# A change to a kernel

A Trainium2 kernel in raw Bass for eight cores. Each change is traced through the code before it is run; then its result is given, and at the end why.

## The inputs

From the reference program:

~~~python
D_MODEL = 2048
BATCH = 2
SEQ = 4096
DEPTH = 1
ROPE_THETA = 500000.0
EPS = 1e-6
A_GROUPS = 8
A_GROUP_DIM = 128
A_WIDTH = A_GROUPS * A_GROUP_DIM
CHUNK = 128
B_HEADS = 8
B_KV_HEADS = 2
B_HEAD_DIM = 128
B_WIDTH = B_HEADS * B_HEAD_DIM
IDX_HEADS = 16
IDX_DIM = 64
TOPK_MAX = 256
Q_BLOCK = 128
M_HEADS = 4
M_HEAD_DIM = 256
M_WIDTH = M_HEADS * M_HEAD_DIM
MEM_LEN = 256
SPLIT_SIZES = (
    A_WIDTH, A_WIDTH, A_WIDTH,
    B_WIDTH, B_KV_HEADS * B_HEAD_DIM, B_KV_HEADS * B_HEAD_DIM,
    B_WIDTH,
    IDX_HEADS * IDX_DIM, IDX_DIM, IDX_HEADS,
    M_WIDTH, M_WIDTH,
    D_MODEL, D_MODEL, D_MODEL,
)
D_IN = sum(SPLIT_SIZES)
SPLIT_OFFSETS = tuple(int(o) for o in np.cumsum(SPLIT_SIZES)[:-1])
def setup_inputs(seed: int = 0) -> dict:
    key = jax.random.key(seed)
    ks = jax.random.split(key, 24)
    f32 = jnp.float32
    nrm = lambda k, shape, scale: jax.random.normal(k, shape, f32) * scale
    L = DEPTH
    return {
        'x': jax.random.normal(ks[0], (BATCH, SEQ, D_MODEL), f32),
        'mem': jax.random.normal(ks[1], (BATCH, MEM_LEN, D_MODEL), f32),
        'positions': jnp.arange(SEQ, dtype=jnp.int32)[None, :]
                     + jax.random.randint(ks[2], (BATCH, 1), 0, 1024, dtype=jnp.int32),
        'norm_gain': 1.0 + nrm(ks[3], (L, D_MODEL), 0.01),
        'w_in': nrm(ks[4], (L, D_MODEL, D_IN), D_MODEL ** -0.5),
        'gmlp_ln_gain': 1.0 + nrm(ks[5], (L, A_WIDTH), 0.01),
        'gmlp_ln_bias': nrm(ks[6], (L, A_WIDTH), 0.01),
        'spatial_w': nrm(ks[7], (L, A_GROUPS, CHUNK, CHUNK), CHUNK ** -0.5),
        'spatial_b': 1.0 + nrm(ks[8], (L, A_GROUPS, CHUNK), 0.1),
        'w_branch_a': nrm(ks[9], (L, A_WIDTH, D_MODEL), A_WIDTH ** -0.5),
        'q_norm_gain': 1.0 + nrm(ks[10], (L, B_HEAD_DIM), 0.01),
        'k_norm_gain': 1.0 + nrm(ks[11], (L, B_HEAD_DIM), 0.01),
        'idx_k_ln_gain': 1.0 + nrm(ks[12], (L, IDX_DIM), 0.01),
        'idx_k_ln_bias': nrm(ks[13], (L, IDX_DIM), 0.01),
        'w_branch_b': nrm(ks[14], (L, B_WIDTH, D_MODEL), B_WIDTH ** -0.5),
        'mem_norm_gain': 1.0 + nrm(ks[15], (L, D_MODEL), 0.01),
        'w_mem_kv': nrm(ks[16], (L, D_MODEL, 2 * M_WIDTH), D_MODEL ** -0.5),
        'mem_q_norm_gain': 1.0 + nrm(ks[17], (L, M_HEAD_DIM), 0.01),
        'mem_k_norm_gain': 1.0 + nrm(ks[18], (L, M_HEAD_DIM), 0.01),
        'w_branch_m': nrm(ks[19], (L, M_WIDTH, D_MODEL), M_WIDTH ** -0.5),
        'w_out': nrm(ks[20], (L, D_MODEL, D_MODEL), D_MODEL ** -0.5),
    }
~~~

## The kernel

This version passes the check below. Parts that the changes do not touch are left out, as marked.

~~~python
import numpy as np
import concourse.bass as bass
import concourse.mybir as mybir
from concourse.bass_utils import run_bass_kernel_spmd
F32 = mybir.dt.float32
BF16 = mybir.dt.bfloat16
I32 = mybir.dt.int32
AF = mybir.ActivationFunctionType
ALU = mybir.AluOpType
AX = mybir.AxisListType
D = 2048
SEQ = 4096
NB = 8
NOWN = NB * 128
# ... lines 15 to 31 left out
class Signal:
    def __init__(self, nc, name, table, counted, step=1):
        self.sem = nc.alloc_semaphore(name)
        self.table = table
# ... lines 36 to 38 left out
    def mark(self, *event):
        self.n += self.step
        self.table[event] = self.n
        return self.sem
    def at(self, *event):
        return self.sem, self.table[event] if self.counted else self.table.get(event, 1)
class Banks:
# ... lines 46 to 50 left out
    def take(self, name, drained, bank=None):
        if bank is None:
            bank = self.i % self.n
            self.i += 1
        before, self.tenant[bank] = self.tenant[bank], drained
        self.where[name] = bank
        return bank, before
    def of(self, name):
        return self.where.get(name, 0)
class Mem:
# ... lines 61 to 63 left out
    def tile(self, name, free, dtype):
        free = list(free)
        size = int(np.prod(free)) * (2 if dtype == BF16 else 4)
        off = self.top
        self.top += (size + 31) // 32 * 32
        assert self.top <= SBUF_HI, f"{name}: {self.top} > {SBUF_HI}"
        t = self.nc.alloc_sbuf_tensor_at(name, [128, int(np.prod(free))], dtype, offset=off)
        ap = t[:, :]
        if len(free) == 2:
            ap = ap.rearrange("p (a b) -> p a b", a=free[0], b=free[1])
        elif len(free) == 3:
            ap = ap.rearrange("p (a b c) -> p a b c", a=free[0], b=free[1], c=free[2])
        return ap
class Prog:
    def __init__(self, nc, table, where, counted):
        self.nc = nc
        self.table = table
        self.counted = counted
        self.banks = Banks(where)
        self.PE = self.counter("pe_done")
        self.ACT = self.counter("act_done")
        self.DVE = self.counter("dve_done")
        self.POOL = self.counter("pool_done")
# ... lines 87 to 94 left out
        self.CM = self.counter("mask_in", 16)
# ... lines 96 to 100 left out
    def counter(self, name, step=1):
        return Signal(self.nc, name, self.table.setdefault(name, {}), self.counted, step)
    def declare(self):
        def di(name, shape, dt=F32):
            return self.nc.dram_tensor(name, list(shape), dt, kind="ExternalInput").ap()
# ... lines 106 to 125 left out
        self.y = self.nc.dram_tensor("y", [NOWN, D], F32, kind="ExternalOutput").ap()
    def plan(self):
        m = self.m = Mem(self.nc)
        self.psum = self.nc.alloc_psum_tensor("ps", [128, 8, 512], F32)
        self.ident = m.tile("ident", [128], BF16)
        self.ones = m.tile("ones", [128], BF16)
# ... lines 132 to 134 left out
        self.iwf = m.tile("iwf", [NB, 16], F32)
        self.cmnegb = m.tile("cmnegb", [512], BF16)
# ... lines 137 to 140 left out
        self.Vt = m.tile("Vt", [32, 256], BF16)
# ... lines 142 to 145 left out
        self.BT = m.tile("BT", [8, NOWN], BF16)
# ... lines 147 to 152 left out
        self.Sb = [m.tile("S0", [SEQ], F32)]
        b1e_top = m.top
        self.diag = [m.tile(f"diag{i}", [16, 128], BF16) for i in range(2)]
        self.negmT = m.tile("negmT", [32, 128], BF16)
        self.Sb.append(m.tile("S1", [SEQ], F32))
        m.top = b1e_top
        self.zb = [m.tile(f"zb{i}", [512], BF16) for i in range(4)]
        m.top = wbase
        self.relu = [m.tile(f"relu{i}", [512], BF16) for i in range(4)]
        self.Pb = [m.tile(f"P{i}", [512], BF16) for i in range(4)]
# ... lines 163 to 168 stand in the diff
        self.x = [m.tile(f"x{i}", [D], F32) for i in range(4)]
        assert m.top == s_top
        m.top = bt_top
        self.hTt = [m.tile(f"hTt{i}", [16, 128], BF16) for i in range(3)]
        self.kn = [m.tile(f"kn{i}", [4, 256], BF16) for i in range(2)]
        assert m.top == wbase
        m.top = s_top
        xs_top = m.top
        self.xs = [m.tile(f"xs{i}", [D], BF16) for i in range(3)]
        self.gain = m.tile("gain", [D], F32)
# ... lines 179 to 222 left out
        self.vln = m.tile("vln", [NB, 1024], BF16)
# ... lines 224 to 246 left out
    def bank(self, b):
        return self.psum[:, b, :]
    def bank_bf(self, b):
        return self.psum[:, b, :].bitcast(BF16)
# ... lines 251 to 255 left out
    def act_rows(self, e, site, bufs, t, dst, dst_free=None):
# ... lines 257 to 264 left out
        e.activation(out=sm[:, 1:2], in_=sm[:, 0:1], func=AF.Sqrt, bias=self.col(C_EPS), scale=1.0 / D).then_inc(self.ACT.mark(site, "sd", t), 1)
# ... lines 266 to 268 left out
        pb = self.bank_bf(self.banks.of((site, "tr", t, 0)))
        e.activation(out=dst[:, 0:8, :], in_=pb.rearrange("p (c t) -> p c t", c=8), func=AF.Copy).then_inc(self.ACT.mark(site, "hT", t), 1)
    def dve_rows(self, e, site, bufs, t, dst, dst_free=None):
        sm = bufs["small"][t % 4]
        e.wait_ge(*self.ACT.at(site, "sd", t))
        e.reciprocal(out=sm[:, 2:3], in_=sm[:, 1:2]).then_inc(self.DVE.mark(site, "rstd", t), 1)
# ... lines 275 to 278 left out
        e.scalar_tensor_tensor(out=bufs["xs"][t % 2], in0=bufs["x"][t % 2], scalar=sm[:, 2:3], in1=bufs["g"], op0=ALU.mult, op1=ALU.mult).then_inc(self.DVE.mark(site, "xs", t), 1)
# ... lines 280 to 282 left out
        pb = self.bank_bf(self.banks.of((site, "tr", t, 1)))
        e.tensor_copy(out=dst[:, 8:16, :], in_=pb.rearrange("p (c t) -> p c t", c=8)).then_inc(self.DVE.mark(site, "hT", t), 1)
    def pe_rows(self, e, site, bufs, t):
        e.wait_ge(*self.DVE.at(site, "xs", t))
        for half in range(2):
# ... lines 288 to 290 left out
            pb = self.bank_bf(b)
# ... lines 292 to 295 left out
    def pe_proj(self, e, name, drained, lhs, rhs, n=512, kc=16):
        b, before = self.banks.take(name, drained)
# ... lines 298 to 307 left out
    def pool_const(self, e):
        e.memset(self.identf, 0.0).then_inc(self.POOL.mark("const", 0), 1)
        e.wait_ge(*self.POOL.at("const", 0))
        e.affine_select(out=self.identf, in_=self.identf, pattern=[[-1, 128]], compare_op=ALU.not_equal, fill=1.0, base=0, channel_multiplier=1).then_inc(self.POOL.mark("const", 1), 1)
    def sp_const(self, e):
        e.dma_start(out=self.rows, in_=self.rows_d).then_inc(self.CONST.mark("rows"), 16)
        e.dma_start(out=self.cols, in_=self.cols_d).then_inc(self.CONST.mark("cols"), 16)
        e.dma_start(out=self.pow2, in_=self.pow2_d).then_inc(self.CONST.mark("all"), 16)
    def dve_const(self, e):
        e.memset(self.ones, 1.0).then_inc(self.DVE.mark("const", 0), 1)
        e.wait_ge(*self.POOL.at("const", 1))
        e.tensor_copy(out=self.ident, in_=self.identf).then_inc(self.DVE.mark("const", "all"), 1)
# ... lines 320 to 340 left out
    def pe_tr(self, e, t):
        e.wait_ge(*self.DVE.at("k", "xs", t))
        for half in range(2):
# ... lines 344 to 346 left out
            pb = self.bank_bf(b)
# ... lines 348 to 367 left out
    def pe_ktr(self, e, g):
        b, before = self.banks.take(("k", "ktr", g), (self.DVE, "k", "kT", g))
# ... lines 370 to 372 left out
        pb = self.bank_bf(b)
# ... lines 374 to 377 left out
        b, before = self.banks.take(("k", "itr", g), (self.ACT, "k", "ikT", g))
# ... lines 379 to 381 left out
        pb = self.bank_bf(b)
# ... lines 383 to 394 left out
    def act_hT(self, e, t):
# ... lines 396 to 399 left out
        pb = self.bank_bf(self.banks.of(("k", "tr", t, 0)))
# ... lines 401 to 420 left out
    def act_ikT(self, e, g):
        e.wait_ge(*self.PE.at("k", "itr", g))
        pb = self.bank_bf(self.banks.of(("k", "itr", g)))
# ... lines 424 to 471 left out
        e.reciprocal(out=sm[:, 2:3], in_=sm[:, 1:2]).then_inc(self.DVE.mark("k", "rstd", t), 1)
# ... lines 473 to 476 left out
    def dve_hT(self, e, t):
# ... lines 478 to 481 left out
        pb = self.bank_bf(self.banks.of(("k", "tr", t, 1)))
# ... lines 483 to 492 left out
    def dve_keys(self, e, t):
# ... lines 494 to 497 left out
        e.reciprocal(out=ks[:, 5:8], in_=ks[:, 5:8]).then_inc(self.DVE.mark("k", "krs", t), 1)
        e.wait_ge(*self.DVE.at("k", "krs", t))
        if tt == 0 and g >= 2:
            e.wait_ge(*self.PE.at("k", "ktr", g - 2))
            e.wait_ge(*self.POOL.at("k", "ikd", g - 2))
        for h in range(2):
            e.scalar_tensor_tensor(out=self.kn[g % 2][:, tt, h * 128:(h + 1) * 128], in0=ps[:, h * 128:(h + 1) * 128], scalar=ks[:, 6 + h:7 + h], in1=self.row(R_GK), op0=ALU.mult, op1=ALU.mult).then_inc(self.DVE.mark("k", "kn", t, h), 1)
        e.tensor_scalar(out=self.ikc[g % 2][:, tt, :], in0=ps[:, 256:320], scalar1=ks[:, 0:1], scalar2=ks[:, 5:6], op0=ALU.subtract, op1=ALU.mult).then_inc(self.DVE.mark("k", "ikn", t), 1)
    def dve_kT(self, e, g):
        e.wait_ge(*self.PE.at("k", "ktr", g))
        pb = self.bank_bf(self.banks.of(("k", "ktr", g)))
        e.tensor_copy(out=self.kT[:, :, g * 512:(g + 1) * 512], in_=pb.rearrange("p (h s) -> p h s", h=2)).then_inc(self.DVE.mark("k", "kT", g), 1)
# ... lines 510 to 525 left out
    def pool_rope(self, e, ev, x1, x2, cos, sin, tmp, before):
        a, b, c, d = tmp
        if before is not None:
            e.wait_ge(*self.POOL.at(*before))
        e.tensor_tensor(out=a, in0=x1, in1=cos, op=ALU.mult).then_inc(self.POOL.mark(*ev, "r", 0), 1)
        e.tensor_tensor(out=b, in0=x2, in1=sin, op=ALU.mult).then_inc(self.POOL.mark(*ev, "r", 1), 1)
        e.tensor_tensor(out=c, in0=x2, in1=cos, op=ALU.mult).then_inc(self.POOL.mark(*ev, "r", 2), 1)
        e.tensor_tensor(out=d, in0=x1, in1=sin, op=ALU.mult).then_inc(self.POOL.mark(*ev, "r", 3), 1)
        e.wait_ge(*self.POOL.at(*ev, "r", 3))
        e.tensor_tensor(out=x1, in0=a, in1=b, op=ALU.subtract).then_inc(self.POOL.mark(*ev, "r", 4), 1)
        e.tensor_tensor(out=x2, in0=c, in1=d, op=ALU.add).then_inc(self.POOL.mark(*ev), 1)
    def pool_kv(self, e):
        e.wait_ge(*self.ACT.at("k", "trig", 1))
        e.wait_ge(*self.CONST.at("all"))
        for g in range(8):
# ... lines 541 to 543 left out
            e.tensor_tensor(out=ikc, in0=ikc, in1=self.row(R_GIK).unsqueeze(1).to_broadcast([128, 4, 64]), op=ALU.mult).then_inc(self.POOL.mark("k", "ikg", g), 1)
            e.wait_ge(*self.POOL.at("k", "ikg", g))
            e.tensor_tensor(out=ikc, in0=ikc, in1=self.row(R_BIK).unsqueeze(1).to_broadcast([128, 4, 64]), op=ALU.add).then_inc(self.POOL.mark("k", "ikb", g), 1)
            kn = self.kn[g % 2].rearrange("p t (h d) -> p t h d", h=2)
            cosk = self.cos24[:, ts, 0:16].unsqueeze(2).to_broadcast([128, 4, 2, 16])
            sink = self.sin24[:, ts, 0:16].unsqueeze(2).to_broadcast([128, 4, 2, 16])
# ... lines 550 to 553 left out
            e.wait_ge(*self.POOL.at("k", "irope", g))
            if g >= 1:
                e.wait_ge(*self.PE.at("k", "itr", g - 1))
            e.tensor_copy(out=self.ikd.rearrange("p t (y d) -> p t y d", y=2), in_=ikc.unsqueeze(2).to_broadcast([128, 4, 2, 64])).then_inc(self.POOL.mark("k", "ikd", g), 1)
# ... lines 558 to 576 left out
    def pe_qtr(self, e, u):
        b, before = self.banks.take(("q", "tr", u), (self.DVE, "q", "T", u) if u < 16 else (self.ACT, "q", "T", u))
        if before:
            e.wait_ge(*before[0].at(*before[1:]))
        e.wait_ge(*self.POOL.at("q", "rope", u))
        pb = self.bank_bf(b)
        for c in range(4):
            i = e.transpose(out=pb[:, c * 128:(c + 1) * 128], in_=self.qn[u % 4][:, c * 128:(c + 1) * 128], identity=self.ident)
        i.then_inc(self.PE.mark("q", "tr", u), 1)
    def act_q(self, e):
        for u in range(34):
            if u < 32:
                ch, i, qs = self.q_where(u)
                ps = self.bank(self.banks.of(("q", "raw", u)))
                e.wait_ge(*self.PE.at("q", "raw", u))
                if u < 16:
                    if u >= 4:
                        e.wait_ge(*self.PE.at("q", "tr", u - 4))
                    e.activation(out=self.qn[u % 4], in_=ps, func=AF.Copy).then_inc(self.ACT.mark("q", "n", u), 1)
                else:
# ... lines 597 to 599 left out
                    for h in range(4):
# ... lines 601 to 604 left out
                        e.activation(out=self.qsq, in_=ps[:, h * 128:(h + 1) * 128], func=AF.Square, scale=float(128 ** -0.5), accum_out=ss[:, h:h + 1]).then_inc(self.ACT.mark("q", "sq", u, h), 1)
                    e.wait_ge(*self.ACT.at("q", "sq", u, 3))
                    e.activation(out=ss[:, 4:8], in_=ss[:, 0:4], func=AF.Sqrt, bias=self.col(C_EPS), scale=1.0).then_inc(self.ACT.mark("q", "sd", u), 1)
# ... lines 608 to 611 left out
    def act_qT(self, e, u):
        ch, i, qs = self.q_where(u)
        e.wait_ge(*self.PE.at("q", "tr", u))
        pb = self.bank_bf(self.banks.of(("q", "tr", u)))
        e.activation(out=self.qT[:, 4 * (ch - 2):4 * (ch - 1), qs], in_=pb[:, 0:512].rearrange("p (c t) -> p c t", c=4), func=AF.Copy).then_inc(self.ACT.mark("q", "T", u), 1)
    def dve_q(self, e):
        e.tensor_scalar(out=self.gqs, in0=self.row(R_GQ), scalar1=float(128 ** -0.5), scalar2=None, op0=ALU.mult).then_inc(self.DVE.mark("gqs"), 1)
        for u in range(2, 34):
            if u == 2:
                self.dve_kT(e, 7)
            if 16 <= u < 32:
                ps = self.bank(self.banks.of(("q", "raw", u)))
                ss = self.qss[u % 2]
                e.wait_ge(*self.ACT.at("q", "sd", u))
                e.reciprocal(out=ss[:, 8:12], in_=ss[:, 4:8]).then_inc(self.DVE.mark("q", "rs", u), 1)
                e.wait_ge(*self.DVE.at("q", "rs", u))
# ... lines 628 to 630 left out
                for h in range(4):
                    e.scalar_tensor_tensor(out=self.qn[u % 4][:, h * 128:(h + 1) * 128], in0=ps[:, h * 128:(h + 1) * 128], scalar=ss[:, 8 + h:9 + h], in1=self.gqs, op0=ALU.mult, op1=ALU.mult).then_inc(self.DVE.mark("q", "n", u, h), 1)
            if u < 18:
                ch, i, qs = self.q_where(u - 2)
                e.wait_ge(*self.PE.at("q", "tr", u - 2))
                pb = self.bank_bf(self.banks.of(("q", "tr", u - 2)))
                e.tensor_copy(out=self.iqT[:, 4 * ch:4 * ch + 4, qs], in_=pb[:, 0:512].rearrange("p (c t) -> p c t", c=4)).then_inc(self.DVE.mark("q", "T", u - 2), 1)
    def pool_q(self, e):
        e.dma_start(out=self.cmnegb, in_=self.cmneg_d).then_inc(self.CM.mark("all"), 16)
        for u in range(32):
# ... lines 641 to 645 left out
                nh, hd, f0 = 8, 8, 16
            else:
                e.wait_ge(*self.DVE.at("q", "n", u, 3))
                nh, hd, f0 = 4, 16, 0
            qn = self.qn[u % 4].rearrange("p (h d) -> p h d", h=nh)
            cos = self.cos24[:, 4 * i, f0:f0 + hd].unsqueeze(1).to_broadcast([128, nh, hd])
            sin = self.sin24[:, 4 * i, f0:f0 + hd].unsqueeze(1).to_broadcast([128, nh, hd])
            tmp = [r[:, u % 2 * 64:u % 2 * 64 + 64].rearrange("p (h d) -> p h d", h=nh) for r in self.rt]
            self.pool_rope(e, ("q", "rope", u), qn[:, :, 0:hd], qn[:, :, hd:2 * hd], cos, sin, tmp, ("q", "rope", u - 2) if u >= 2 else ("k", "ikd", 7))
    def idx_steps(self, i):
# ... lines 656 to 708 stand in the diff
        hi0, lo0, mid, cnt, tmp, thr = (self.bis[:, j:j + 1] for j in range(6))
        DVE = self.DVE
        e.wait_ge(*self.ACT.at("S", i, i))
        e.tensor_reduce(out=hi0, in_=Sv, axis=AX.X, op=ALU.max).then_inc(DVE.mark("hi", i), 1)
        ls = slice(i * 512, (i + 1) * 512)
        e.tensor_scalar(out=self.lmin, in0=S[:, ls], scalar1=-1.0e29, scalar2=2.0e30, op0=ALU.is_lt, op1=ALU.mult).then_inc(DVE.mark("lm", i), 1)
        e.wait_ge(*DVE.at("lm", i))
        e.tensor_tensor(out=self.lmin, in0=self.lmin, in1=S[:, ls], op=ALU.add).then_inc(DVE.mark("lm2", i), 1)
        e.wait_ge(*DVE.at("lm2", i))
        e.tensor_reduce(out=lo0, in_=self.lmin, axis=AX.X, op=ALU.min).then_inc(DVE.mark("lo", i), 1)
        e.wait_ge(*DVE.at("lo", i))
        if i > 0:
            e.tensor_reduce(out=tmp, in_=S[:, 0:i * 512], axis=AX.X, op=ALU.min).then_inc(DVE.mark("lo2", i), 1)
# ... lines 722 to 724 left out
        e.tensor_tensor(out=tmp, in0=lo0, in1=lo0, op=ALU.mult).then_inc(DVE.mark("b1", i), 1)
        e.wait_ge(*DVE.at("b1", i))
        e.scalar_tensor_tensor(out=tmp, in0=hi0, scalar=hi0, in1=tmp, op0=ALU.mult, op1=ALU.add).then_inc(DVE.mark("b2", i), 1)
        e.wait_ge(*DVE.at("b2", i))
        e.tensor_scalar(out=tmp, in0=tmp, scalar1=1.0, scalar2=-1.0e-4, op0=ALU.add, op1=ALU.mult).then_inc(DVE.mark("b3", i), 1)
# ... lines 730 to 736 left out
        e.tensor_scalar(out=self.wtab, in0=self.pow2, scalar1=tmp, scalar2=None, op0=ALU.mult).then_inc(DVE.mark("b7", i), 1)
        e.wait_ge(*DVE.at("b7", i))
        e.tensor_tensor(out=mid, in0=lo0, in1=self.wtab[:, 0:1], op=ALU.add).then_inc(DVE.mark("mid", i, -1), 1)
        for k in range(NIT):
# ... lines 741 to 743 left out
            e.tensor_scalar(out=tmp, in0=cnt, scalar1=TOPK - 0.5, scalar2=self.wtab[:, k:k + 1], op0=ALU.is_ge, op1=ALU.mult).then_inc(DVE.mark("up", i, k), 1)
# ... lines 745 to 747 left out
        e.tensor_tensor(out=thr, in0=mid, in1=self.wtab[:, NIT:NIT + 1], op=ALU.subtract).then_inc(DVE.mark("thr", i), 1)
        e.wait_ge(*DVE.at("thr", i))
        nt = 4 * (i + 1)
        for c8 in range((nt + 7) // 8):
            n8 = min(8, nt - c8 * 8)
            if c8 > 0:
                e.wait_ge(*self.PE.at("mT", i, c8 - 1))
            e.tensor_scalar(out=self.negc[:, 0:n8 * 128], in0=S[:, c8 * 1024:c8 * 1024 + n8 * 128], scalar1=thr, scalar2=-30000.0, op0=ALU.is_lt, op1=ALU.mult).then_inc(DVE.mark("negc", i, c8), 1)
            e.wait_ge(*self.PE.at("mT", i, c8))
            if i >= 1 and c8 == 0:
# ... lines 758 to 837 stand in the diff
        return (n // 2 % 4 + n % 2) % 2 == 0
    def gate_sig(self, n):
        return self.DVE if self.gate_on_vector(n) else self.POOL
    def pe_gate(self, e, site, j0):
        for n in range(16):
            ch, c, hs = self.gate_where(n)
            j = j0 + ch
            if n % 8 == 0:
                e.wait_ge(*self.W[j % 2].at("w", j))
            wc = (c % 4) * 128
            self.pe_proj(e, (site, "z", n), (self.ACT, site, "z", n), lambda k: self.wbuf[j % 2][:, k, wc:wc + 128], lambda k: self.hT[:, k, hs])
    def act_gate(self, e, site, zb):
        for n in range(16):
# ... lines 851 to 853 left out
            e.activation(out=zb[n % 4], in_=self.bank(self.banks.of((site, "z", n))), func=AF.Silu).then_inc(self.ACT.mark(site, "z", n), 1)
    def dve_gate(self, e, site, zb, XT):
        for n in range(16):
            if self.gate_on_vector(n):
                ch, c, hs = self.gate_where(n)
                e.wait_ge(*self.ACT.at(site, "z", n))
                e.tensor_tensor(out=XT[:, c, hs], in0=XT[:, c, hs], in1=zb[n % 4], op=ALU.mult).then_inc(self.DVE.mark(site, "gated", n), 1)
    def pool_gate_unit(self, e, site, zb, XT, n):
        if not self.gate_on_vector(n):
            ch, c, hs = self.gate_where(n)
            e.wait_ge(*self.ACT.at(site, "z", n))
            e.tensor_tensor(out=XT[:, c, hs], in0=XT[:, c, hs], in1=zb[n % 4], op=ALU.mult).then_inc(self.POOL.mark(site, "gated", n), 1)
    def pool_gate_b(self, e):
        for j in (5, 6):
            self.pool_w(e, j, self.w_in, O_BZ + (j - 5) * 512, 512, None)
        for n in range(16):
            self.pool_gate_unit(e, "B", self.zb, self.BT, n)
# ... lines 871 to 882 left out
    def pe_mnorm(self, e, site, u, n):
        b, before = self.banks.take((site, "ss", u), (self.ACT, site, "ln", u))
        if before:
            e.wait_ge(*before[0].at(*before[1:]))
        for dc in range(2):
            e.wait_ge(*self.ACT.at(site, "sq", u, dc))
            i = e.matmul(self.bank(b)[:, 0:n], lhsT=self.ones, rhs=self.msq[2 * (u % 2) + dc][:, 0:n], start=(dc == 0), stop=(dc == 1))
        i.then_inc(self.PE.mark(site, "ss", u), 1)
    def act_mnorm(self, e, site, u, n):
        for dc in range(2):
# ... lines 893 to 895 left out
            elif site == "mq":
                e.wait_ge(*self.PE.at("km", "ss", u + 2))
            e.activation(out=self.msq[2 * (u % 2) + dc][:, 0:n], in_=self.bank(self.banks.of((site, "raw", u, dc)))[:, 0:n], func=AF.Square).then_inc(self.ACT.mark(site, "sq", u, dc), 1)
# ... lines 899 to 902 left out
        elif site == "mq":
            e.wait_ge(*self.DVE.at("km", "n", u + 2, 1))
        e.activation(out=sd, in_=self.bank(self.banks.of((site, "ss", u)))[:, 0:n], func=AF.Ln, bias=self.col(C_EPS), scale=1.0 / 256).then_inc(self.ACT.mark(site, "ln", u), 1)
        e.wait_ge(*self.ACT.at(site, "ln", u))
        e.activation(out=sd, in_=sd, func=AF.Exp, scale=-0.5).then_inc(self.ACT.mark(site, "rstd", u), 1)
    def dve_mnorm(self, e, site, u, n, dst, gain):
        e.wait_ge(*self.ACT.at(site, "rstd", u))
        for dc in range(2):
            e.scalar_tensor_tensor(out=dst(dc), in0=self.bank(self.banks.of((site, "raw", u, dc)))[:, 0:n], scalar=gain[:, dc:dc + 1], in1=self.msd[u % 2][:, 0:n], op0=ALU.mult, op1=ALU.mult).then_inc(self.DVE.mark(site, "n", u, dc), 1)
    def pe_mem(self, e):
# ... lines 913 to 941 left out
        for u in range(8):
            h, hs = u // 2, slice((u % 2) * 512, (u % 2 + 1) * 512)
            for mt in range(2):
                b, before = self.banks.take(("ml", u, mt), (self.ACT, "mP", u, mt))
# ... lines 946 to 950 left out
            b, before = self.banks.take(("ms", u), (self.DVE, "mrs", u))
# ... lines 952 to 965 left out
    def act_mem(self, e):
# ... lines 967 to 971 left out
        for ch in range(2):
            for mt in range(2):
                e.wait_ge(*self.PE.at("vm", ch, mt))
                e.activation(out=self.vm[:, mt, ch * 512:(ch + 1) * 512], in_=self.bank(self.banks.of(("vm", ch, mt))), func=AF.Copy).then_inc(self.ACT.mark("vm", ch, mt), 1)
        for u in range(8):
            self.act_mnorm(e, "mq", u, 512)
        for u in range(8):
            for mt in range(2):
# ... lines 980 to 982 left out
                e.activation(out=self.mP[mt], in_=self.bank(self.banks.of(("ml", u, mt))), func=AF.Exp).then_inc(self.ACT.mark("mP", u, mt), 1)
        self.act_gate(e, "M", self.zm)
    def dve_mem(self, e):
        e.tensor_scalar(out=self.gms[:, 0:2], in0=self.col(C_GMQ0, 2), scalar1=float(256 ** -0.5), scalar2=None, op0=ALU.mult).then_inc(self.DVE.mark("gms"), 1)
# ... lines 987 to 994 left out
        for u in range(8):
            h, hs = u // 2, slice((u % 2) * 512, (u % 2 + 1) * 512)
            rs = self.mrs[u % 2]
# ... lines 998 to 1069 left out
    def dve_gmlp(self, e):
        e.wait_ge(*self.POOL.at("tril"))
        e.tensor_copy(out=self.wsT, in_=self.wsf).then_inc(self.DVE.mark("wsT"), 1)
        for i in range(NB):
# ... lines 1074 to 1080 left out
            e.reciprocal(out=sm[:, 15:16], in_=sm[:, 14:15]).then_inc(self.DVE.mark("vrs", i), 1)
            e.wait_ge(*self.DVE.at("vrs", i))
            if i >= 3:
                e.wait_ge(*self.POOL.at("vln", i - 3))
            e.tensor_scalar(out=self.vt[i % 3], in0=self.gv, scalar1=sm[:, 12:13], scalar2=sm[:, 15:16], op0=ALU.subtract, op1=ALU.mult).then_inc(self.DVE.mark("vn", i), 1)
        e.wait_ge(*self.LN.at("all"))
        e.wait_ge(*self.ACT.at("A", "u", 15))
        e.wait_ge(*self.POOL.at("vln", NB - 1))
        for i in range(NB):
            qs = slice(i * 128, (i + 1) * 128)
            for gh in range(2):
                t1 = self.vt[(i * 2 + gh) % 3][:, 0:512]
                e.wait_ge(*self.PE.at("sg", i, gh))
                e.tensor_tensor(out=t1, in0=self.bank(self.banks.of(("sg", i, gh))), in1=self.sbt[:, gh * 4:(gh + 1) * 4, :].rearrange("p g t -> p (g t)"), op=ALU.add).then_inc(self.DVE.mark("sgb", i, gh), 1)
                e.wait_ge(*self.DVE.at("sgb", i, gh))
                e.tensor_tensor(out=self.AT[:, gh * 4:(gh + 1) * 4, qs], in0=t1.rearrange("p (g t) -> p g t", g=4), in1=self.AT[:, gh * 4:(gh + 1) * 4, qs], op=ALU.mult).then_inc(self.DVE.mark("sgu", i, gh), 1)
        e.wait_ge(*self.DVE.at("sgu", NB - 1, 1))
# ... lines 1098 to 1101 left out
    def pool_merge(self, e):
        branches = ((O_GA, self.w_a), (O_GB, self.w_b), (O_GM, self.w_m))
        for n in range(96):
# ... lines 1105 to 1112 left out
            if bi > 0:
                e.wait_ge(*self.DVE.at("gy", n))
                dst = self.accm[:, nn, hs] if bi == 1 else self.mergedT[:, nq * 4 + nn, hs]
                if bi == 2:
                    e.wait_ge(*self.POOL.at("merged", n - 8))
                e.tensor_tensor(out=dst, in0=self.accm[:, nn, hs], in1=self.sg[n % 3], op=ALU.add).then_inc(self.POOL.mark("merged", n), 1)
    def pe_merge(self, e):
        for n in range(96):
            qb, nq, bi, nn, hs = self.merge_where(n)
            j = 21 + qb
            XT = (self.AT, self.BT, self.MT)[bi]
# ... lines 1124 to 1129 left out
    def merge_free(self, n):
        return self.DVE.at("gy", n) if self.merge_where(n)[2] == 0 else self.POOL.at("merged", n)
    def act_merge(self, e):
        for n in range(96):
# ... lines 1134 to 1136 left out
            e.activation(out=self.sg[n % 3], in_=self.bank(self.banks.of(("g", n))), func=AF.Sigmoid).then_inc(self.ACT.mark("sg", n), 1)
    def dve_merge(self, e):
        for n in range(96):
# ... lines 1140 to 1143 left out
            if bi == 0:
                dst = self.accm[:, nn, hs]
                if nq >= 1:
                    e.wait_ge(*self.POOL.at("merged", n - 8))
            e.tensor_tensor(out=dst, in0=self.bank(self.banks.of(("y", n))), in1=self.sg[n % 3], op=ALU.mult).then_inc(self.DVE.mark("gy", n), 1)
    def out_where(self, n):
        dch, i = n // NB, n % NB
# ... lines 1151 to 1167 left out
    def dve_out(self, e):
        for n in range(32):
# ... lines 1170 to 1173 left out
            e.tensor_tensor(out=self.ot[n % 3], in0=self.bank(self.banks.of(("out", n))), in1=self.xo[n % 3], op=ALU.add).then_inc(self.DVE.mark("res", n), 1)
# ... lines 1175 to 1194 left out
    def scalar_program(self, e):
# ... lines 1196 to 1198 left out
        self.act_dsa(e)
# ... lines 1200 to 1209 left out
    def vector_program(self, e):
# ... lines 1211 to 1214 left out
        self.dve_dsa(e)
        self.stage_end(e, 2)
        self.dve_gate(e, "B", self.zb, self.BT)
        self.stage_end(e, 3)
        self.dve_mem(e)
        self.stage_end(e, 4)
        self.dve_gmlp(e)
        self.stage_end(e, 5)
        self.dve_merge(e)
        self.stage_end(e, 6)
        self.dve_out(e)
    def gpsimd_program(self, e):
        self.pool_const(e)
        self.pool_wkv(e)
# ... lines 1229 to 1234 stand in the diff
        self.pool_mem(e)
        self.stage_end(e, 4)
        self.pool_gmlp(e)
        self.stage_end(e, 5)
        self.pool_merge(e)
        self.stage_end(e, 6)
        self.pool_out(e)
    def sync_program(self, e):
        self.sp_kv(e)
        self.stage_end(e, 1)
# ... lines 1245 to 1254 left out
def build_program():
    table, where = {}, {}
    for counted in (False, True):
        nc = bass.Bass("TRN2", target_bir_lowering=False)
        prog = Prog(nc, table, where, counted)
# ... lines 1260 to 1273 left out
def _get_prog():
    if not _PROG:
        _PROG.append(build_program())
    return _PROG[0]
def make_in_maps(x, mem, positions, norm_gain, w_in, gmlp_ln_gain, gmlp_ln_bias, spatial_w, spatial_b, w_branch_a,
# ... lines 1279 to 1303 left out
    for c in range(8):
        b, j = c // 4, c % 4
        own = np.concatenate([np.arange((j + 4 * i) * 128, (j + 4 * i + 1) * 128) for i in range(NB)])
        tiles = [[4 * i + j] + [4 * i + q for q in range(4) if q != j] for i in range(NB)]
        order = np.concatenate([np.arange(t * 128, (t + 1) * 128) for grp in tiles for t in grp])
        cm = np.zeros((128, 4, 128), np.float32)
        for n, q in enumerate(tiles[0]):
            if q > j:
                cm[:, n, :] = NEG
            elif q == j:
                cm[:, n, :] = np.where(tt[None, :] <= tt[:, None], 0.0, NEG)
        m = dict(shared)
        m["xall"] = np.ascontiguousarray(x[b][order])
        m["xown"] = np.ascontiguousarray(x[b][own])
        m["pos"] = np.ascontiguousarray(positions[b][order].reshape(32, 128).T)
        m["memx"] = mem[b]
        m["cmneg"] = cm.reshape(128, 512)
        in_maps.append(m)
    return in_maps
def kernel(**inputs):
# ... lines 1324 to 1327 left out
    for c in range(8):
        b, j = c // 4, c % 4
        yc = np.asarray(res.results[c]["y"])
        for i in range(NB):
# ... lines 1332 to 1334 left out
~~~

## The check

Each version is built for the chip and then run in the instruction-level simulator with its race detector on. The run must end, and the outputs must be finite and agree with the reference within bounds. A version can fail by a data race, a semaphore race, a deadlock, NaN or inf, wrong values, a read of memory that it has not written, or a refusal by the build. The simulator fills memory that was never written with NaN and refuses most reads of bytes that still belong to an earlier tile.

## Change 1, to the kernel above

~~~diff
--- before.py
+++ after.py
@@ -163,6 +163,7 @@
         self.negc = m.tile("negc", [1024], BF16)
         self.lmin = m.tile("lmin", [512], F32)
         self.rsum = [m.tile(f"rsum{i}", [512], F32) for i in range(2)]
+        self.osb = [m.tile(f"osb{i}", [512], F32) for i in range(2)]
         self.junkb = m.tile("junkb", [SEQ], BF16)
         assert m.top <= b1_top
         m.top = b1_top
@@ -656,53 +657,86 @@
         return [(c, h) for c in range(i + 1) for h in range(16)]
     def att_steps(self, i):
         return [(kvh, kt) for kvh in range(2) for kt in range(4 * (i + 1))]
-    def relu_no(self, i, n):
-        return 16 * (i * (i + 1) // 2) + n
+    def idx_back(self, i, n, back):
+        n -= back
+        while n < 0 and i > 0:
+            i -= 1
+            n += 16 * (i + 1)
+        return (i, n) if n >= 0 else None
+    def att_back(self, i, n, back):
+        n -= back
+        while n < 0 and i > 0:
+            i -= 1
+            n += 8 * (i + 1)
+        return (i, n) if n >= 0 else None
+    def idx_ticks(self, i):
+        ticks = [("prod0", i, 0)]
+        for n, (c, h) in enumerate(self.idx_steps(i)):
+            ticks.append(("idx", i, n))
+            if h == 1 and c > 0:
+                ticks.append(("S", i, c - 1))
+        return ticks + [("S", i, i)]
+    def att_ticks(self, i):
+        nt = 4 * (i + 1)
+        ticks = [("mask", i, c8) for c8 in range((nt + 7) // 8)] + [("logit0", i, 0)]
+        for n in range(2 * nt):
+            ticks.append(("att", i, n))
+            if n == nt:
+                ticks.append(("fin", i, 0))
+        return ticks + [("fin", i, 1)]
+    def dsa_order(self):
+        order = self.idx_ticks(0) + self.idx_ticks(1)
+        for i in range(NB):
+            a = self.att_ticks(i)
+            b = self.idx_ticks(i + 2) if i + 2 < NB else []
+            na = nb = 0
+            while na < len(a) or nb < len(b):
+                if nb == len(b) or (na < len(a) and na * len(b) <= nb * len(a)):
+                    order.append(a[na])
+                    na += 1
+                else:
+                    order.append(b[nb])
+                    nb += 1
+        return order
     def pe_prod(self, e, i, n):
         c, h = self.idx_steps(i)[n]
         p, sub = h // 2, h % 2
         half = slice(sub * 64, (sub + 1) * 64)
-        b, before = self.banks.take(("prod", i, n), (self.ACT, "relu", i, n), (0, 1, 5)[n % 3])
+        b, before = self.banks.take(("prod", i, n), (self.ACT, "relu", i, n), n % 2)
         if before:
             e.wait_ge(*before[0].at(*before[1:]))
         e.matmul(self.bank(b), lhsT=self.iqT[half, p, i * 128:(i + 1) * 128], rhs=self.ikT[half, c * 512:(c + 1) * 512], start=True, stop=True).then_inc(self.PE.mark("prod", i, n), 1)
-    def pe_idx(self, e, i):
+    def pe_idx(self, e, i, n):
         steps = self.idx_steps(i)
-        dg = self.diag[i % 2]
-        e.wait_ge(*self.DVE.at("diag", i))
-        self.pe_prod(e, i, 0)
-        self.pe_prod(e, i, 1)
-        for n, (c, h) in enumerate(steps):
-            last = c == i
-            if h == 0:
-                b, before = self.banks.take(("score", i, c), (self.ACT, "S", i, c), 2 + c % 2)
-                if before:
-                    e.wait_ge(*before[0].at(*before[1:]))
-            e.wait_ge(*self.ACT.at("relu", i, n))
-            m = e.matmul(self.bank(b), lhsT=dg[:, h, :], rhs=self.relu[n % 4], start=(h == 0), stop=(h == 15 and not last))
-            m.then_inc(self.PE.mark("wsum", i, n), 1)
-            if h == 15 and last:
-                e.wait_ge(*self.CM.at("all"))
-                e.matmul(self.bank(b), lhsT=self.ident, rhs=self.cmnegb, start=False, stop=True).then_inc(self.PE.mark("score", i, c), 1)
-            elif h == 15:
-                self.PE.table[("score", i, c)] = self.PE.n
-            if n + 2 < len(steps):
-                self.pe_prod(e, i, n + 2)
-    def act_idx(self, e, i):
-        for n, (c, h) in enumerate(self.idx_steps(i)):
-            e.wait_ge(*self.PE.at("prod", i, n))
-            if n >= 4:
-                e.wait_ge(*self.PE.at("wsum", i, n - 4))
-            e.activation(out=self.relu[n % 4], in_=self.bank(self.banks.of(("prod", i, n))), func=AF.Relu).then_inc(self.ACT.mark("relu", i, n), 1)
-            if h == 15:
-                if i >= 2:
-                    e.wait_ge(*self.DVE.at("negc", i - 2, (4 * (i - 1) + 7) // 8 - 1))
-                e.wait_ge(*self.PE.at("score", i, c))
-                e.activation(out=self.Sb[i % 2][:, c * 512:(c + 1) * 512], in_=self.bank(self.banks.of(("score", i, c))), func=AF.Copy).then_inc(self.ACT.mark("S", i, c), 1)
-    def dve_diag(self, e, i):
+        c, h = steps[n]
+        last = c == i
+        if h == 0:
+            b, before = self.banks.take(("score", i, c), (self.ACT, "S", i, c), (2, 7)[c % 2])
+            if before:
+                e.wait_ge(*before[0].at(*before[1:]))
+        b = self.bank(self.banks.of(("score", i, c)))
+        e.wait_ge(*self.ACT.at("relu", i, n))
+        e.matmul(b, lhsT=self.diag[i % 2][:, h, :], rhs=self.relu[n % 4], start=(h == 0), stop=(h == 15 and not last)).then_inc(self.PE.mark("wsum", i, n), 1)
+        if h == 15 and last:
+            e.wait_ge(*self.CM.at("all"))
+            e.matmul(b, lhsT=self.ident, rhs=self.cmnegb, start=False, stop=True).then_inc(self.PE.mark("masked", i), 1)
+        if n + 2 < len(steps):
+            self.pe_prod(e, i, n + 2)
+    def act_relu(self, e, i, n):
+        e.wait_ge(*self.PE.at("prod", i, n))
+        back = self.idx_back(i, n, 4)
+        if back:
+            e.wait_ge(*self.PE.at("wsum", *back))
+        e.activation(out=self.relu[n % 4], in_=self.bank(self.banks.of(("prod", i, n))), func=AF.Relu).then_inc(self.ACT.mark("relu", i, n), 1)
+    def act_score(self, e, i, c):
         if i >= 2:
-            e.wait_ge(*self.PE.at("score", i - 2, i - 2))
-        e.tensor_tensor(out=self.diag[i % 2], in0=self.ident.unsqueeze(1).to_broadcast([128, 16, 128]), in1=self.iwf[:, i, :].unsqueeze(2).to_broadcast([128, 16, 128]), op=ALU.mult).then_inc(self.DVE.mark("diag", i), 1)
+            e.wait_ge(*self.DVE.at("negc", i - 2, (4 * (i - 1) + 7) // 8 - 1))
+        e.wait_ge(*(self.PE.at("masked", i) if c == i else self.PE.at("wsum", i, 16 * c + 15)))
+        e.activation(out=self.Sb[i % 2][:, c * 512:(c + 1) * 512], in_=self.bank(self.banks.of(("score", i, c))), func=AF.Copy).then_inc(self.ACT.mark("S", i, c), 1)
+    def pool_diag(self, e, i):
+        if i >= 2:
+            e.wait_ge(*self.PE.at("masked", i - 2))
+        e.tensor_tensor(out=self.diag[i % 2], in0=self.ident.unsqueeze(1).to_broadcast([128, 16, 128]), in1=self.iwf[:, i, :].unsqueeze(2).to_broadcast([128, 16, 128]), op=ALU.mult).then_inc(self.POOL.mark("diag", i), 1)
     def dve_bis(self, e, i):
         S, nk = self.Sb[i % 2], 512 * (i + 1)
         Sv = S[:, 0:nk]
@@ -758,80 +792,87 @@
                 e.wait_ge(*self.PE.at("sum", i - 1, 8 * i - 1))
             pb = self.bank_bf(self.banks.of(("mT", i, c8)))
             e.tensor_copy(out=self.negmT[:, c8 * 8:c8 * 8 + n8, :], in_=pb[:, 0:n8 * 128].rearrange("p (c t) -> p c t", c=n8)).then_inc(DVE.mark("negmT", i, c8), 1)
-    def pe_mask(self, e, i):
-        nt = 4 * (i + 1)
-        for c8 in range((nt + 7) // 8):
-            n8 = min(8, nt - c8 * 8)
-            b, before = self.banks.take(("mT", i, c8), (self.DVE, "negmT", i, c8), 4 + c8 % 2)
-            if before:
-                e.wait_ge(*before[0].at(*before[1:]))
-            e.wait_ge(*self.DVE.at("negc", i, c8))
-            pb = self.bank_bf(b)
-            for t8 in range(n8):
-                m = e.transpose(out=pb[:, t8 * 128:(t8 + 1) * 128], in_=self.negc[:, t8 * 128:(t8 + 1) * 128], identity=self.ident)
-            m.then_inc(self.PE.mark("mT", i, c8), 1)
+    def pe_mask(self, e, i, c8):
+        n8 = min(8, 4 * (i + 1) - c8 * 8)
+        b, before = self.banks.take(("mT", i, c8), (self.DVE, "negmT", i, c8), 3 + c8 % 2)
+        if before:
+            e.wait_ge(*before[0].at(*before[1:]))
+        e.wait_ge(*self.DVE.at("negc", i, c8))
+        pb = self.bank_bf(b)
+        for t8 in range(n8):
+            m = e.transpose(out=pb[:, t8 * 128:(t8 + 1) * 128], in_=self.negc[:, t8 * 128:(t8 + 1) * 128], identity=self.ident)
+        m.then_inc(self.PE.mark("mT", i, c8), 1)
     def pe_logit(self, e, i, n):
         kvh, kt = self.att_steps(i)[n]
-        b, before = self.banks.take(("logit", i, n), (self.ACT, "P", i, n), 4 + n % 2)
+        b, before = self.banks.take(("logit", i, n), (self.ACT, "P", i, n), 3 + n % 2)
         if before:
             e.wait_ge(*before[0].at(*before[1:]))
         lg4 = self.bank(b).rearrange("p (h t) -> p h t", h=4)
         e.matmul(lg4, lhsT=self.kT[:, kvh, kt * 128:(kt + 1) * 128], rhs=self.qT[:, 4 * kvh:4 * kvh + 4, i * 128:(i + 1) * 128], start=True, stop=False)
         e.wait_ge(*self.DVE.at("negmT", i, kt // 8))
         e.matmul(lg4, lhsT=self.ident, rhs=self.negmT[:, kt, :].unsqueeze(1).to_broadcast([128, 4, 128]), start=False, stop=True).then_inc(self.PE.mark("logit", i, n), 1)
-    def pe_att(self, e, i):
+    def pe_att(self, e, i, n):
         nt = 4 * (i + 1)
-        steps = self.att_steps(i)
-        self.pe_logit(e, i, 0)
-        for n, (kvh, kt) in enumerate(steps):
-            if kt == 0:
-                bo, before = self.banks.take(("o", i, kvh), (self.DVE, "BT", i, kvh), 6 if kvh == 0 else 2)
+        kvh, kt = self.att_steps(i)[n]
+        if n + 1 < 2 * nt:
+            self.pe_logit(e, i, n + 1)
+        if kt == 0:
+            for name, bank in (("o", 5), ("os", 6)):
+                b, before = self.banks.take((name, i, kvh), (self.ACT, name, i, kvh), bank)
                 if before:
                     e.wait_ge(*before[0].at(*before[1:]))
-                bs, before = self.banks.take(("os", i, kvh), (self.DVE, "rsum", i, kvh), 7 if kvh == 0 else 3)
-                if before:
-                    e.wait_ge(*before[0].at(*before[1:]))
-            if n + 1 < len(steps):
-                self.pe_logit(e, i, n + 1)
-            e.wait_ge(*self.ACT.at("P", i, n))
-            e.matmul(self.bank(bo), lhsT=self.Vt[:, kt, kvh * 128:(kvh + 1) * 128], rhs=self.Pb[n % 4], start=(kt == 0), stop=(kt == nt - 1))
-            e.matmul(self.bank(bs), lhsT=self.ones, rhs=self.Pb[n % 4], start=(kt == 0), stop=(kt == nt - 1)).then_inc(self.PE.mark("sum", i, n), 1)
-    def act_att(self, e, i):
-        for n in range(len(self.att_steps(i))):
-            e.wait_ge(*self.PE.at("logit", i, n))
-            if n >= 4:
-                e.wait_ge(*self.PE.at("sum", i, n - 4))
-            elif i >= 1:
-                e.wait_ge(*self.PE.at("sum", i - 1, 8 * i - 1))
-            e.activation(out=self.Pb[n % 4], in_=self.bank(self.banks.of(("logit", i, n))), func=AF.Exp).then_inc(self.ACT.mark("P", i, n), 1)
-    def dve_att(self, e, i):
-        nt = 4 * (i + 1)
-        for kvh in range(2):
-            e.wait_ge(*self.PE.at("sum", i, (kvh + 1) * nt - 1))
-            rs = self.rsum[kvh]
-            e.reciprocal(out=rs, in_=self.bank(self.banks.of(("os", i, kvh)))).then_inc(self.DVE.mark("rsum", i, kvh), 1)
-            e.wait_ge(*self.DVE.at("rsum", i, kvh))
-            e.tensor_tensor(out=self.BT[:, 4 * kvh:4 * kvh + 4, i * 128:(i + 1) * 128], in0=self.bank(self.banks.of(("o", i, kvh))).rearrange("p (h t) -> p h t", h=4), in1=rs.rearrange("p (h t) -> p h t", h=4), op=ALU.mult).then_inc(self.DVE.mark("BT", i, kvh), 1)
+        e.wait_ge(*self.ACT.at("P", i, n))
+        e.matmul(self.bank(5), lhsT=self.Vt[:, kt, kvh * 128:(kvh + 1) * 128], rhs=self.Pb[n % 4], start=(kt == 0), stop=(kt == nt - 1))
+        e.matmul(self.bank(6), lhsT=self.ones, rhs=self.Pb[n % 4], start=(kt == 0), stop=(kt == nt - 1)).then_inc(self.PE.mark("sum", i, n), 1)
+    def act_p(self, e, i, n):
+        e.wait_ge(*self.PE.at("logit", i, n))
+        back = self.att_back(i, n, 4)
+        if back:
+            e.wait_ge(*self.PE.at("sum", *back))
+        e.activation(out=self.Pb[n % 4], in_=self.bank(self.banks.of(("logit", i, n))), func=AF.Exp).then_inc(self.ACT.mark("P", i, n), 1)
+    def act_fin(self, e, i, kvh):
+        e.wait_ge(*self.PE.at("sum", i, 4 * (i + 1) * (kvh + 1) - 1))
+        if i >= 1:
+            e.wait_ge(*self.POOL.at("BT", i - 1, kvh))
+        e.activation(out=self.osb[kvh], in_=self.bank(5), func=AF.Copy).then_inc(self.ACT.mark("o", i, kvh), 1)
+        e.activation(out=self.rsum[kvh], in_=self.bank(6), func=AF.Copy).then_inc(self.ACT.mark("os", i, kvh), 1)
+    def pool_fin(self, e, i, kvh):
+        e.wait_ge(*self.ACT.at("os", i, kvh))
+        four = lambda ap: ap.rearrange("p (h t) -> p h t", h=4)
+        e.tensor_tensor(out=self.BT[:, 4 * kvh:4 * kvh + 4, i * 128:(i + 1) * 128], in0=four(self.osb[kvh]), in1=four(self.rsum[kvh]), op=ALU.divide).then_inc(self.POOL.mark("BT", i, kvh), 1)
     def pe_dsa(self, e):
-        self.pe_idx(e, 0)
+        for kind, i, n in self.dsa_order():
+            if kind == "prod0":
+                e.wait_ge(*self.POOL.at("diag", i))
+                self.pe_prod(e, i, 0)
+                self.pe_prod(e, i, 1)
+            elif kind == "idx":
+                self.pe_idx(e, i, n)
+            elif kind == "mask":
+                self.pe_mask(e, i, n)
+            elif kind == "logit0":
+                self.pe_logit(e, i, 0)
+            elif kind == "att":
+                self.pe_att(e, i, n)
+    def act_dsa(self, e):
+        for kind, i, n in self.dsa_order():
+            if kind == "idx":
+                self.act_relu(e, i, n)
+            elif kind == "S":
+                self.act_score(e, i, n)
+            elif kind == "att":
+                self.act_p(e, i, n)
+            elif kind == "fin":
+                self.act_fin(e, i, n)
+    def dve_dsa(self, e):
         for i in range(NB):
-            if i + 1 < NB:
-                self.pe_idx(e, i + 1)
-            self.pe_mask(e, i)
-            self.pe_att(e, i)
-    def act_dsa(self, e):
-        self.act_idx(e, 0)
-        for i in range(NB):
-            if i + 1 < NB:
-                self.act_idx(e, i + 1)
-            self.act_att(e, i)
-    def dve_dsa(self, e):
-        self.dve_diag(e, 0)
-        for i in range(NB):
-            if i + 1 < NB:
-                self.dve_diag(e, i + 1)
             self.dve_bis(e, i)
-            self.dve_att(e, i)
+    def pool_dsa(self, e):
+        for kind, i, n in self.dsa_order():
+            if kind == "prod0":
+                self.pool_diag(e, i)
+            elif kind == "fin":
+                self.pool_fin(e, i, n)
     def gate_where(self, n):
         return n // 8, n // 2, slice((n % 2) * 512, (n % 2 + 1) * 512)
     def gate_on_vector(self, n):
@@ -1229,6 +1270,7 @@
         self.pool_kv(e)
         self.pool_q(e)
         self.stage_end(e, 1)
+        self.pool_dsa(e)
         self.stage_end(e, 2)
         self.pool_gate_b(e)
         self.stage_end(e, 3)
~~~

### Trace

1. The diff, in order.
   - `osb`: two 2048-byte SBUF tiles are added between `rsum` and `junkb`, under `assert m.top <= b1_top`.
   - `idx_back`, `att_back`, `idx_ticks`, `att_ticks`, `dsa_order`: a static tick list replaces the old block order.
   - `pe_prod`: banks become `n % 2`, that is 0 and 1.
   - `pe_idx`, `act_relu`, `act_score`: one step per call. Score banks are 2 and 7. The `score` mark is replaced by `wsum` and `masked`.
   - `pool_diag` replaces `dve_diag`.
   - `pe_mask`, `pe_logit`: banks become 3 and 4.
   - `pe_att`: accumulators sit in banks 5 and 6, freed by ACT `o` and `os`.
   - `act_fin`, `pool_fin`: ACT copies banks 5 and 6 to `osb` and `rsum`; GpSimd divides into `BT`.
   - The `pe_dsa`, `act_dsa` and `pool_dsa` drivers walk the ticks, `dve_dsa` runs only `dve_bis` for each block, and `self.pool_dsa(e)` is added to the gpsimd program.

2. Space. `relu` 4096 + `Pb` 4096 + `negc` 2048 + `lmin` 2048 + `rsum` 4096 + `osb` 4096 + `junkb` 8192 = 28672 bytes from `wbase`. The lines that set `b1_top` are left out, so the total cannot be compared with its limit.

3. Operands. `act_fin` reads PSUM on ScalarE and writes fp32 SBUF. `pool_fin` and `pool_diag` touch SBUF only, which respects the Trainium skill's PSUM page, where GpSimd cannot reach PSUM. Whether `ALU.divide` is accepted on GpSimd the Trainium skill does not say; nothing printed refuses it.

4. Are the ring indices right across blocks? `idx_back(2, 0, 4)`: n = -4, i becomes 1, n = -4 + 32 = 28, the fourth-last of 32 steps. `att_back(1, 0, 4)`: n = -4 + 8 = 4 of 8 steps. Both lengths are multiples of 4, so `relu[n % 4]` and `Pb[n % 4]` keep rotating. These hold.

5. Product banks. `pe_prod(i, n + 2)` takes bank `n % 2`, whose tenant is ACT `relu(i, n)`. `pe_idx` has just waited for that event. At a new block, bank 0 was last used by an even step whose relu was already awaited. This closes. One consequence matters later: when PE has finished `("idx", i, n)`, the furthest product issued is n + 2, and no more.

6. Score and `Sb`. `S(2,0)` waits DVE `negc(0, 0)`. DVE marks `negc(0, 0)` after ACT `S(0, 0)`, which is an earlier tick, so DVE reaches it. For i = 5, three masks fall within the first a-ticks, well before `S(7,0)` at b index 19. `diag[i % 2]` is rewritten only after `masked(i - 2)`, which follows every `wsum` on PE; the skill's TensorE page says matmuls complete in program order. Both close.

7. Readers of the new SBUF tiles. `pool_fin` waits ACT `os`, after `o` on the same FIFO. `act_fin` for i >= 1 waits POOL `BT(i - 1, kvh)` before overwriting. The later gate reads of `BT` rely on `stage_end`, whose body is left out.

8. Accumulator handover. In `pe_att`, when `kt == 0`, the code runs `self.banks.take((name, i, kvh), (self.ACT, name, i, kvh), bank)` and waits on the former tenant. For kvh = 1, at n = nt, that tenant is ACT `("o", i, 0)`, marked by tick `("fin", i, 0)`. `att_ticks` appends `fin` right after `("att", i, nt)`. So PE, inside tick `att(i, nt)`, waits for something ACT does in a later tick. Can ACT always get there while PE stands still?
   Without interleaving, yes. `act_p(i, nt)` needs `logit(i, nt)`, issued in tick `att(i, nt - 1)`, and `sum(i, nt - 4)`. `act_fin` needs `sum(i, nt - 1)`. All are issued.

9. With interleaving the ticks between `att(i, nt)` and `fin(i, 0)` count. Take i = 0, nt = 4.
   - a: mask, logit0, att0, att1, att2, att3, att4, fin0, att5, att6, att7, fin1. Length 12, so att4 is a[6] and fin0 is a[7].
   - b = `idx_ticks(2)`: prod0 + 48 idx + `S(2,0)`, `S(2,1)` + `S(2,2)` = 52.
   - An a tick is emitted when `na * 52 <= nb * 12`. For a[6]: 312 <= 12·nb, nb = 26. For a[7]: 364 <= 12·nb, nb = 31.
   
   So b[26] to b[30] stand between them. b[0] is prod0, b[1] to b[18] are idx 0 to 17, b[19] is `S(2,0)`, b[20] is idx 18. Hence b[26] to b[30] are idx 24 to 28.

10. PE at a[6] has run idx up to 23 and issued products up to 25. It issues `logit(0, 5)`, whose bank was freed by `P(0, 3)`, then waits ACT `("o", 0, 0)`. That is a real wait: `before` is the tenant left by n = 0 of the same block.
    ACT runs `act_p(0, 4)`, then `act_relu(2, 24)` and `act_relu(2, 25)`, whose products exist and whose `wsum` 20 and 21 are issued. Then `act_relu(2, 26)` executes `e.wait_ge(*self.PE.at("prod", 2, 26))`. `prod(2, 26)` is issued only at the end of PE's tick `idx(2, 24)`, which lies behind the blocked `att(0, 4)`. ACT's queue is strict FIFO, so `act_fin(0, 0)` cannot pass it.
    PE waits for ACT `o(0,0)`; ACT waits for PE `prod(2, 26)`. The cycle closes on every schedule.

11. Could a count be met early? In the counted pass `at` returns the exact mark of each event. The `o(0,0)` mark comes after those of relu 24 to 28 on `act_done`, and `prod(2, 26)` has its own later `pe_done` value. Nothing else increments these for the two engines. The cycle stays closed.

12. Later rounds behave alike where enough b ticks intervene; i = 1 has 69 against 21 ticks, about 3.3 per a tick. The first round already stops.

13. Weighing. Space and the divide operand stay undecided, and no race appears in the printed waits. The PE/ACT cycle at `att(0, 4)` is certain and comes in the first attention block. The forecast is that the run never ends.

Verdict before the run: it deadlocks (chance of passing: 3 in 100).

### Result

The version was refused by the build.

~~~text
AssertionError: tensor_tensor on nc.gpsimd: divide with in0 dt.float32, in1 dt.float32 and out dt.bfloat16 has no Pool-engine datapath: with a floating-point out the Pool engine runs only pow, or add, subtract and mult on floating-point inputs (neuron-cc: NCC_IBIR766 "the Pool engine only supports pow/add/subtract/mult for float TensorTensor", or NCC_IXCG966 / NCC_IXCG083 when in0 is a 32- or 64-bit integer); use nc.vector.tensor_tensor
  line 1306, in build_program: block.gpsimd(prog.gpsimd_program)
  line 1273, in gpsimd_program: self.pool_dsa(e)
  line 875, in pool_dsa: self.pool_fin(e, i, n)
  line 842, in pool_fin: e.tensor_tensor(out=self.BT[:, 4 * kvh:4 * kvh + 4, i * 128:(i + 1) * 128], in0=four(self.osb[kvh]), in1=four(self.rsum[kvh]), op=ALU.divide).then_inc(self.POOL.mark("BT", i, kvh), 1)
~~~

## Trying a fix

The build refuses the `tensor_tensor` in `pool_fin`, reached from `pool_dsa`: GpSimd has no float divide, and the call has fp32 `osb` and `rsum` with bf16 `BT`. The change's `op=ALU.divide` sets it off. GpSimd may multiply, so a reciprocal must reach it; `dve_dsa` should stay free of finishing. ScalarE already drains bank 6, so Ln, then Exp with scale -1, supplies it, separated by a wait; GpSimd waits for the second result.

The refusal also hides the cycle of steps 8 to 10: PE in `att(0, 4)` waits for `o(0, 0)`, while ACT waits for `prod(2, 26)` before reaching `fin(0, 0)`. That tick must precede `att(i, nt)`; its input `sum(i, nt - 1)` is already issued in the tick `att(i, nt - 1)`.

~~~diff
--- before.py
+++ after.py
@@ -681,7 +681,7 @@
         ticks = [("mask", i, c8) for c8 in range((nt + 7) // 8)] + [("logit0", i, 0)]
         for n in range(2 * nt):
-            ticks.append(("att", i, n))
             if n == nt:
                 ticks.append(("fin", i, 0))
+            ticks.append(("att", i, n))
         return ticks + [("fin", i, 1)]
     def dsa_order(self):
@@ -836,9 +836,11 @@
             e.wait_ge(*self.POOL.at("BT", i - 1, kvh))
         e.activation(out=self.osb[kvh], in_=self.bank(5), func=AF.Copy).then_inc(self.ACT.mark("o", i, kvh), 1)
-        e.activation(out=self.rsum[kvh], in_=self.bank(6), func=AF.Copy).then_inc(self.ACT.mark("os", i, kvh), 1)
+        e.activation(out=self.rsum[kvh], in_=self.bank(6), func=AF.Ln).then_inc(self.ACT.mark("os", i, kvh), 1)
+        e.wait_ge(*self.ACT.at("os", i, kvh))
+        e.activation(out=self.rsum[kvh], in_=self.rsum[kvh], func=AF.Exp, scale=-1.0).then_inc(self.ACT.mark("rs", i, kvh), 1)
     def pool_fin(self, e, i, kvh):
-        e.wait_ge(*self.ACT.at("os", i, kvh))
+        e.wait_ge(*self.ACT.at("rs", i, kvh))
         four = lambda ap: ap.rearrange("p (h t) -> p h t", h=4)
-        e.tensor_tensor(out=self.BT[:, 4 * kvh:4 * kvh + 4, i * 128:(i + 1) * 128], in0=four(self.osb[kvh]), in1=four(self.rsum[kvh]), op=ALU.divide).then_inc(self.POOL.mark("BT", i, kvh), 1)
+        e.tensor_tensor(out=self.BT[:, 4 * kvh:4 * kvh + 4, i * 128:(i + 1) * 128], in0=four(self.osb[kvh]), in1=four(self.rsum[kvh]), op=ALU.mult).then_inc(self.POOL.mark("BT", i, kvh), 1)
     def pe_dsa(self, e):
         for kind, i, n in self.dsa_order():
~~~

GpSimd now multiplies, which the message allows. With `fin(i, 0)` ahead of `att(i, nt)`, the printed PE, ACT, DVE and Pool waits name events of the same tick or an earlier one, without a cycle inside a tick. The softmax sums are positive, so Ln and Exp give the reciprocal closely enough for bf16. The tile plan is unchanged. What remains is risk in left-out lines: `stage_end`, or a wait on a removed mark such as `score`. Passing is likely. Chance of passing: 82 in 100.

The patched version passed the check.

The run confirms that the build takes the multiply and that the patched schedule ends with values in bounds; the patched version was not run on a chip. The patch cures the refusal and keeps finishing off VectorE. It gives up the plain copy of bank 6: ScalarE runs one more activation and a wait per `fin`, and `P(i, nt)` now queues behind `fin(i, 0)`. No run tested the tick move alone, so its need rests on the trace.

## Why change 1 failed

The deciding rule comes from the build's message: the Pool engine's legal operations depend on the operand types, and a float output leaves a short list without division. Before the change VectorE made the reciprocal and then multiplied, so the rule never applied. The hidden second fault has its own rule: when in-order engines walk one tick list, it is enough that each wait names work of an earlier tick, or of the same tick without a cycle. A wait on a later tick, as in step 8, is safe only if nothing queued ahead of that work needs the waiting engine to move on; the interleaved `idx` ticks broke that condition.

On a chip. The build refuses this version, so no program exists and nothing reaches a chip.

The trace in hindsight. Step 3 reached the right line and left the question open. The removed `dve_att` divided on VectorE, by `reciprocal` then `ALU.mult`; every other printed Pool `tensor_tensor` uses mult, add or subtract. The new operation was therefore the first of its kind among the printed lines of that engine. Step 13 then left it undecided below a fault met only at run time, although a build refusal is met earlier.

The deadlock of steps 8 to 11 survives a recount: 12 a ticks, 52 b ticks, idx 24 to 28 between `("att", 0, 4)` and `("fin", 0, 0)`. It was not run, since the build stopped first, so the verdict foresaw a failure but of the wrong kind. The patched version does not have it, because ACT's copy now precedes the tick that waits on it.

Step 12 miscounts: for i = 1 the a list is 1 + 1 + 16 + 2 = 20 ticks, so 69 against 20, about 3.45.

To carry over. When arithmetic moves from VectorE to the Pool engine, check the ALU operation together with the operand dtypes: by this message a floating-point out allows a `tensor_tensor` there only pow, or add, subtract and mult on floating-point inputs, so a divide has to be recast in those operations, as here with a reciprocal made on ScalarE, or moved to VectorE as `reciprocal` then `ALU.mult`, as in the removed `dve_att`. Where a move leaves such legality open, rank it ahead of any run-time fault, because the build meets it first.
